# A change to a kernel

A Trainium2 kernel in raw Bass. Each change is traced through the code before it is run; then its result is given, and at the end why.

## The inputs

From the reference program:

~~~python
D_MODEL = 1024
BATCH = 1
SEQ = 512
DEPTH = 1
MIX_WIDTH = D_MODEL
CONV_WIDTH = MIX_WIDTH // 2
CONV_GROUPS = 8
CONV_K = 3
MLSTM_HEADS = 4
MLSTM_V_DIM = (MIX_WIDTH - CONV_WIDTH) // MLSTM_HEADS
MLSTM_QK_DIM = MLSTM_V_DIM // 2
CHUNK = 128
D_FF = 2816
FFN_RESIDUAL_SCALE = 0.5
EPS = 1e-6
NEG_INF = -1e30
IN_SIZES = (CONV_WIDTH, CONV_WIDTH, CONV_WIDTH,
            MLSTM_HEADS * MLSTM_QK_DIM, MLSTM_HEADS * MLSTM_QK_DIM,
            MLSTM_HEADS * MLSTM_V_DIM, MLSTM_HEADS * MLSTM_V_DIM,
            2 * MLSTM_HEADS, 2 * MLSTM_HEADS)
W_IN_COLS = sum(IN_SIZES)
N_HEADS = 16
HEAD_DIM = D_MODEL // N_HEADS
D_ATTN = N_HEADS * HEAD_DIM
BLOCK_Q = 128
SB_SCALE = HEAD_DIM ** -0.5
POOL_WINDOWS = (2, 4, 8, 16)
N_POOL_GROUPS = len(POOL_WINDOWS)
D_POOL = D_MODEL
POOL_GROUP_DIM = D_POOL // N_POOL_GROUPS
SPLITS = (D_ATTN, D_ATTN, D_ATTN, D_ATTN, D_POOL, D_POOL, D_MODEL, D_MODEL)
IN_COLS = sum(SPLITS)
_drawn_inputs = setup_inputs
def setup_inputs(seed=0):
    out = dict(first_inputs(seed))
    for name, value in second_inputs(seed + 1).items():
        if name != "x":
            out[name + "_2"] = value
    return out
def setup_inputs(seed=0):
    import zlib
    import numpy as np
    out = dict(_drawn_inputs(seed))
    spreads = {}
    factors = {'conv_b': 4.475,
     'gate_i_bias': 8.0,
     'mlstm_norm': 3.189,
     'norm_ffn2_post': 3.614,
     'norm_gain_2': 8.0,
     'b_ada_2': 8.0,
     'pool_scale_2': 8.0}
    for name, (base, spread) in spreads.items():
        noise = np.random.default_rng([zlib.crc32(name.encode()), seed]).standard_normal(out[name].shape)
        drawn = base * np.exp(spread * noise) if base else spread * noise
        out[name] = __import__('jax').numpy.asarray(drawn.astype(out[name].dtype))
    for name, factor in factors.items():
        out[name] = (out[name] * factor).astype(out[name].dtype)
    return out
~~~

## The kernel

This version passes the check below. Parts that the changes do not touch are left out, as marked.

~~~python
import concourse.bass as bass
from concourse import mybir
from contextlib import ExitStack
fp32 = mybir.dt.float32
f32r = mybir.dt.float32r
bf16 = mybir.dt.bfloat16
ALU = mybir.AluOpType
ACT = mybir.ActivationFunctionType
AX = mybir.AxisListType
P = 128
T = 512
TB = T // P
D = 1024
KD = D // P
FF = 2816
KF = FF // P
SLOT = 2048
CB = SLOT // KD
EPS = 1e-6
NEG = -1e30
ORDER = [7, 6, 4, 0, 1, 2, 3, 5]
HEADS = 4
DK = 64
DV = 128
CONV = 512
QO, KO, VO, OO, GO = 3 * CONV, 3 * CONV + 256, 3 * CONV + 512, 3 * CONV + 1024, 3 * CONV + 1536
PAIRS = 8
WINDOWS = (2, 4, 8, 16)
ZSCALE = 0.125
NFI = 2 * FF // CB
NFO = KF // 2
S_F1I = 0
S_F1O = S_F1I + NFI
S_MIX = S_F1O + NFO
S_MO = S_MIX + 12
S_F2I = S_MO + 4
S_F2O = S_F2I + NFI
S_ATT = S_F2O + NFO
S_POOL = S_ATT + 2 * PAIRS
S_FIN = S_POOL + 9
S_OUT = S_FIN + 16
S_END = S_OUT + 4
POOL_ORDER = [("u", 0), ("u", 1), ("z", 0), ("u", 2), ("z", 1), ("u", 3), ("z", 2), ("z", 3)]
# ... lines 44 to 58 stand in the diff
                    4: [("mm", 1, 0, 0), ("S", 1, 1, 0), ("div", 1, 0, 0)], 5: [("S", 1, 1, 1)], 6: [("mm", 1, 0, 1), ("S", 1, 1, 2), ("div", 1, 0, 1)],
                    7: [("S", 1, 1, 3), ("prep", 1, 1, 0)]}),
         (0, "bg", {0: [("prep", 1, 1, 1), ("weigh", 1, 1, 0)], 1: [("weigh", 1, 1, 1)], 3: [("mm", 1, 1, 0), ("div", 1, 1, 0)],
                    4: [("conv", 0)], 6: [("mm", 1, 1, 1), ("div", 1, 1, 1), ("hn", 1, 0)], 7: [("hn", 1, 1)]}),
         (1, "o", {2: [("hx", 1, 0), ("hx", 1, 1)], 6: [("hy", 1, 0)], 7: [("hy", 1, 1)]}),
         (1, "cg", {0: [("hz", 1, 0)], 1: [("hz", 1, 1)], 2: [("split", 0)], 4: [("split", 1)]}),
         (1, "hc", {}),
         (1, "bg", {0: [("conv", 1)]})]
WORK = {}
# ... lines 68 to 74 stand in the diff
ATT_PE = {0: [("Q", 0, 0), ("Q", 0, 1), ("PV", 1), ("V",)], 1: [("Q", 0, 2)], 2: [("Q", 0, 3)], 4: [("T", 0, 0), ("Q", 1, 0)],
          5: [("T", 0, 1)], 7: [("Q", 1, 1), ("T", 0, 2), ("Q", 1, 2)], 8: [("T", 0, 3)], 9: [("Q", 1, 3)],
          10: [("PV", 0), ("T", 1, 0)], 12: [("T", 1, 1)], 13: [("T", 1, 2)], 15: [("T", 1, 3)]}
ATT_ACT = {0: [("v2",), ("Q", 0, 0), ("sum", 1), ("Q", 0, 1), ("hi", 0, 0), ("V",)], 1: [("Q", 0, 2)], 2: [("Q", 0, 3), ("gah",)],
           4: [("T", 0, 0), ("hi", 0, 1), ("Q", 1, 0)], 5: [("T", 0, 1)], 7: [("T", 0, 2), ("sz",), ("Q", 1, 1)],
           8: [("T", 0, 3), ("Q", 1, 2)], 9: [("Q", 1, 3), ("k own",), ("hi", 1, 0)], 10: [("T", 1, 0), ("hi", 1, 1)],
           12: [("T", 1, 1), ("q own",), ("sum", 0)], 13: [("T", 1, 2), ("k other",)], 15: [("T", 1, 3)]}
ATT_DVE = {0: [("Q", 0, 0), ("sum", 1), ("gate",), ("Q", 0, 1), ("lo", 0, 0), ("V",)], 1: [("Q", 0, 2)],
           4: [("T", 0, 0), ("Q", 0, 3)], 5: [("T", 0, 1), ("lo", 0, 1), ("Q", 1, 0)], 7: [("T", 0, 2), ("zs",), ("Q", 1, 1)],
           8: [("T", 0, 3), ("Q", 1, 2)], 9: [("Q", 1, 3), ("gal",)], 10: [("T", 1, 0), ("lo", 1, 0)],
           12: [("T", 1, 1), ("k low",), ("sum", 0)], 13: [("T", 1, 2), ("q low",)], 15: [("T", 1, 3), ("lo", 1, 1)]}
ATT_LATE = ("PV", 1), ("sum", 1), ("gate",), ("gah",), ("gal",)
class Chain:
    def __init__(self, engine, sem):
        self.engine, self.sem, self.base, self.n, self.i, self.per = engine, sem, 0, 0, None, 0
    def enter(self, i, per, start=0):
        self.base, self.n, self.i, self.per = self.base + self.n - start * per, 0, i, per
    def leave(self, end):
        assert self.n == self.per, self.n
        self.base, self.n, self.i = self.base + end * self.per, 0, None
    def link(self, instruction):
        self.n += 1
        at = self.base + self.n
        if self.i is not None:
            at = self.i * self.per + at
        instruction.then_inc(self.sem, 1)
        self.engine.wait_ge(self.sem, at)
def program(nc, a, out):
    with ExitStack() as ctx:
        keep = ctx
        def sb(name, shape, dt=fp32, where=None):
            return (where or keep).enter_context(nc.sbuf_tensor(name, shape, dt))
        def sem(name):
            return ctx.enter_context(nc.semaphore(name))
# ... lines 109 to 120 left out
        ident = sb("ident", [P, P])
# ... lines 122 to 134 left out
        cT = sb("cT", [P, 2, TB, 64])
# ... lines 136 to 152 left out
        with ExitStack() as phase:
# ... lines 154 to 161 left out
            Mb = sb("Mb", [P, 4, T], where=phase)
            mrow = sb("mrow", [64, T], where=phase)
# ... lines 164 to 206 left out
                zb = sb("zb", [P, KD, T], where=inner)
                uS = sb("uS", [P, 2, T], where=inner)
                p1 = sb("p1", [P, 2, T], where=inner)
            mg = sb("mg", [P, KD, T], where=phase)
            sm = sb("sm", [P, 2, T], where=phase)
            sn = sb("sn", [P, 2, T], where=phase)
        sb2, m1, p2, m2, sz = tt, tt, sq, sq, h7
        pvl, v2 = acc, rstd
        ps = ctx.enter_context(nc.psum_tensor("ps", [P, 8, T], fp32))
        raw_full = [sem(f"raw_full{i}") for i in range(2)]
        hi_done, lo_done, hi_front = sem("hi_done"), sem("lo_done"), sem("hi_front")
        raw_first, hi_first, lo_first = sem("raw_first"), sem("hi_first"), sem("lo_first")
        slot_used = sem("slot_used")
        x_in, par_in = [sem(f"x_in{b}") for b in range(TB)], sem("par_in")
        gates_in = sem("gates_in")
        const_done, par_cols, par_ready = sem("const_done"), sem("par_cols"), sem("par_ready")
        xt_mm = sem("xt_mm")
        x_ready = sem("x_ready")
        x_act = sem("x_act")
        x_odd = sem("x_odd")
        sq_done, acc_step, sum_done = sem("sq_done"), sem("acc_step"), sem("sum_done")
        var_done, rstd_done, rb_done = sem("var_done"), sem("rstd_done"), sem("rb_done")
        bank_done = sem("bank_done")
        gt_done, ut_done = sem("gt_done"), sem("ut_done")
        t_done, ah_done, a_ready = sem("t_done"), sem("ah_done"), sem("a_ready")
        silu_done, hid_ready = sem("silu_done"), sem("hid_ready")
        rhi_done, rlo_done = sem("rhi_done"), sem("rlo_done")
        h7_done = sem("h7_done")
        sc_done, ada_in, ada_step, ada_mm, mod_done = sem("sc_done"), sem("ada_in"), sem("ada_step"), sem("ada_mm"), sem("mod_done")
        act_self, dve_self, pool_self = sem("act_self"), sem("dve_self"), sem("pool_self")
        gpad, gw_hi, gw_lo, gate_mm = sem("gpad"), sem("gw_hi"), sem("gw_lo"), sem("gate_mm")
        edges = sem("edges")
        z_done, abs_done, ln_done, rows_done, erow_done = sem("z_done"), sem("abs_done"), sem("ln_done"), sem("rows_done"), sem("erow_done")
# ... lines 240 to 245 stand in the diff
        att_init = sem("att_init")
        vp_done = sem("vp_done")
        pv_low, pv_sum = sem("pv_low"), sem("pv_sum")
        q_mm, sig_done, w_done, t_mm, thi_done, tlo_done = sem("q_mm"), sem("sig_done"), sem("w_done"), sem("t_mm"), sem("thi_done"), sem("tlo_done")
        v_mm, vhi_done, vlo_done, pv_mm, ga_done, gah_done, gal_done = sem("v_mm"), sem("vhi_done"), sem("vlo_done"), sem("pv_mm"), sem("ga_done"), sem("gah_done"), sem("gal_done")
        qe_done, ke_done, ve_done, sz_done, zs_done = sem("qe_done"), sem("ke_done"), sem("ve_done"), sem("sz_done"), sem("zs_done")
        u_in, zsig, zb_done, d_done, dhi_done, dlo_done = sem("u_in"), sem("zsig"), sem("zb_done"), sem("d_done"), sem("dhi_done"), sem("dlo_done")
        pw_mm, yb_t, ybh_done, ybl_done = sem("pw_mm"), sem("yb_t"), sem("ybh_done"), sem("ybl_done")
        sm_done, m_done, mg_done = sem("sm_done"), sem("m_done"), sem("mg_done")
        ot_mm, ota_done, otv_done, out_done = sem("ot_mm"), sem("ota_done"), sem("otv_done"), sem("out_done")
        vectors = [("norm_ffn1_pre", 8), ("norm_ffn1_post", 8), ("norm_mix_pre", 8), ("norm_mix_post", 8),
                   ("norm_ffn2_pre", 8), ("norm_ffn2_post", 8), ("norm_gain_2", 8), ("final_gain_2", 8),
                   ("c_2", 8), ("b_ada_2", 24), ("pool_scale_2", 8), ("conv_w", 12), ("conv_b", 4), ("mlstm_norm", 4)]
        col, n_par = {}, 0
        for name, rows in vectors:
            col[name] = n_par
            n_par += rows
        def pcol(name, k):
            return par[:, col[name] + k:col[name] + k + 1]
        def load_vectors(engine, names, loaded):
            for name, rows in names:
                at = col[name]
                engine.dma_start(par_rows[at:at + rows, :], flat(a[name]).rearrange("(r p) -> r p", p=P)).then_inc(loaded, 16)
        def flat(ap):
            n = len(ap.shape)
            letters = " ".join("abc"[:n])
            return ap if n == 1 else ap.rearrange(f"{letters} -> ({letters})")
        def wview(name):
            w = a[name]
            w = w.rearrange("o r c -> (o r) c") if len(w.shape) == 3 else w
            return w.rearrange("(k p) c -> p k c", p=P)
        W1I, W1O = wview("w_ffn1_in"), wview("w_ffn1_out")
        W2I, W2O = wview("w_ffn2_in"), wview("w_ffn2_out")
        WMI, WMO = wview("w_mix_in"), wview("w_mix_out")
        WHI, WHO = wview("w_in_2"), wview("w_out_2")
        WBA, WBB = wview("w_branch_a_2"), wview("w_branch_b_2")
        WAD = wview("w_ada_2")
        PWV = a["pool_w_2"].rearrange("o g (k p) c -> p (o g k) c", p=P)
        evacuated = {slot: (pf_done, n) for slot, n in MIX_READ.items()}
        R_F1, R_MO, R_F2, R_OUT = 0, NFO, NFO + 4, 2 * NFO + 4
        def whole(o, last, j):
            return (bank_done, 7 * o + j + 1) if j < 7 else (slot_used, last + 1)
        X_DVE = 5
        FIRST, OTHER = slice(SLOT // 2, SLOT), slice(0, SLOT // 2)
        XB = {0: 0, 1: X_DVE, 2: X_DVE + 8, 3: X_DVE + 16, 4: X_DVE + 20}
        ACC = {stage: 6 * stage - 3 * (stage > 6) for stage in range(8)}
        T_OF = {1: 0, 3: 1, 5: 2, 6: 3, 7: 4}
        OUT_ORDER = ORDER[1:] + ORDER[:1]
        OUT_ACT, OUT_DVE = [4, 1, 7], [2, 3, 5, 0, 6]
        def span(direction, b):
            return (b * P, T) if direction == 0 else (0, (b + 1) * P)
        def gc_at(i):
            return i * (i + 1) // 2 * P + i
        def wt_of(i):
            return Wt[:, i * (i + 1) // 2 * P:(i + 1) * (i + 2) // 2 * P]
# ... lines 301 to 306 stand in the diff
            for b in range(TB):
                sp.dma_start(xtok[:, b, :], a["x"][0, b * P:(b + 1) * P, :]).then_inc(x_in[b], 16)
            load_vectors(sp, vectors[9:], par_in)
            def load(n, source):
                w = raw[n % 2][:, :].rearrange("p (k c) -> p k c", k=source.shape[1])
                sp.dma_start(w, source).then_inc(raw_full[n % 2], 16)
            def load_two(n, left, right):
                w = raw[n % 2][:, :].rearrange("p (k c) -> p k c", k=KD)
                sp.dma_start(w[:, :, 0:P], left).then_inc(raw_full[n % 2], 16)
                sp.dma_start(w[:, :, P:2 * P], right).then_inc(raw_full[n % 2], 16)
            def ffn(base_in, w_in, base_out, w_out):
                if base_in:
                    sp.wait_ge(lo_done, base_in - 1)
                    load(base_in, w_in[:, :, 0:CB])
                else:
                    w = raw[0][:, :].rearrange("p (k c) -> p k c", k=KD)
                    sp.dma_start(w[:, KD // 2:KD, :], w_in[:, KD // 2:KD, 0:CB]).then_inc(raw_first, 16)
                    sp.dma_start(w[:, 0:KD // 2, :], w_in[:, 0:KD // 2, 0:CB]).then_inc(raw_full[0], 16)
                if base_in:
                    sp.wait_ge(lo_done, base_in)
                load(base_in + 1, w_in[:, :, FF:FF + CB])
                with sp.Fori(1, NFI // 2) as i:
                    gate, up = sp.snap(i * CB), sp.snap(i * CB + FF)
                    sp.wait_ge(lo_done, i * 2 + (base_in - 1))
                    load(base_in, w_in[:, :, bass.ds(gate, CB)])
                    sp.wait_ge(lo_done, i * 2 + base_in)
                    load(base_in + 1, w_in[:, :, bass.ds(up, CB)])
                with sp.Fori(0, NFO // 2) as i:
                    chunk = [sp.snap(i * 4), sp.snap(i * 4 + 2)]
                    for j in range(2):
                        sp.wait_ge(lo_done, i * 2 + (base_out + j - 1))
                        load(base_out + j, w_out[:, bass.ds(chunk[j], 2), :])
                sp.wait_ge(lo_done, base_out + NFO - 2)
                load(base_out + NFO - 1, w_out[:, 2 * (NFO - 1):2 * NFO, :])
            ffn(S_F1I, W1I, S_F1O, W1O)
            for j, (p, kind, _) in enumerate(MIXER):
# ... lines 343 to 346 left out
                else:
                    c0 = {"v": VO, "o": OO, "cg": CONV, "hc": 2 * CONV, "bg": 0}[kind] + CB * p
# ... lines 349 to 387 left out
        def _(pool):
# ... lines 389 to 391 left out
            nc.gpsimd.memset(ident[:], 0.0)
# ... lines 393 to 399 left out
            for m in (ident, identb):
# ... lines 401 to 414 left out
            def add_squares(stage):
                for j in range(1, 7):
                    pool.wait_ge(sq_done, 8 * stage + j + 1)
                    if j == 1 and stage:
                        pool.wait_ge(sum_done, stage)
                    if j > 1:
                        pool.wait_ge(acc_step, ACC[stage] + j - 1)
                    nc.gpsimd.tensor_tensor(acc[:], sq[:, 0, :] if j == 1 else acc[:], sq[:, j % 2, :], ALU.add).then_inc(acc_step, 1)
            def add_residual(stage, x_stage):
                for j, k in list(enumerate(ORDER))[1:]:
                    pool.wait_ge(t_done, 8 * T_OF[stage] + j + 1)
                    nc.gpsimd.tensor_tensor(xT[:, k, :], tt[:, j % 2, :], xT[:, k, :], ALU.add).then_inc(x_ready, 1)
            add_squares(0)
            pool.wait_ge(sc_done, 1)
            with pool.Fori(0, 3 * KD) as j:
                chain.enter(j, 3)
                pool.dma_start(ada_raw[:, :, :], WAD[:, :, bass.ds(j * P, P)]).then_inc(ada_in, 16)
                pool.wait_ge(ada_in, j * 16 + 16)
                chain.link(nc.gpsimd.tensor_tensor(ada_raw[:, :, :], ada_raw[:, :, :],
                                                   sc[:, :].unsqueeze(2).to_broadcast([P, KD, P]), ALU.mult))
                chain.link(nc.gpsimd.tensor_tensor(ada_raw[:, 0:4, :], ada_raw[:, 0:4, :], ada_raw[:, 4:8, :], ALU.add))
                chain.link(nc.gpsimd.tensor_tensor(ada_raw[:, 0:2, :], ada_raw[:, 0:2, :], ada_raw[:, 2:4, :], ALU.add))
                nc.gpsimd.tensor_tensor(ada[:, bass.ds(j * P, P)], ada_raw[:, 0, :], ada_raw[:, 1, :],
                                        ALU.add).then_inc(ada_step, 1)
                pool.wait_ge(ada_step, j + 1)
            chain.leave(3 * KD)
            pool.wait_ge(rlo_done, 2)
            nc.gpsimd.memset(gh[:].bitcast(fp32), 0.0)
            nc.gpsimd.memset(gl[:].bitcast(fp32), 0.0).then_inc(gpad, 1)
            add_residual(1, 1)
            pool.wait_ge(slot_used, S_MIX)
            nc.gpsimd.memset(ql[:].bitcast(fp32), 0.0)
            nc.gpsimd.memset(vS[:, :, :, P:P + 1], 1.0)
# ... lines 448 to 453 stand in the diff
            nc.gpsimd.memset(kl[:].bitcast(fp32), 0.0)
            for i in range(TB):
                last = nc.gpsimd.memset(Gc[:, gc_at(i + 1) - 1:gc_at(i + 1)], 1.0)
            last.then_inc(att_init, 1)
            for j in range(1, KD, 2):
                k = ORDER[j]
                pool.wait_ge(t_done, 8 * T_OF[5] + j + 1)
                nc.gpsimd.tensor_tensor(xT[:, k, :], tt[:, j % 2, :], xT[:, k, :], ALU.add).then_inc(x_odd, 1)
            add_squares(7)
        @block.scalar
        def _(act):
            chain = Chain(act, act_self)
            load_vectors(act, vectors[:9], par_in)
            def hi(n, i=0):
                step = landed[n] - landed[n - 2] if n >= 2 else 16
                act.wait_ge(raw_full[n % 2], i * step + landed[n])
                if n >= 2:
                    act.wait_ge(slot_used, i * 2 + (n - 1))
                nc.scalar.activation(wh[n % 2][:], raw[n % 2][:], ACT.Copy).then_inc(hi_done, 1)
            def squares(stage, ready, banks=False):
                for j, k in enumerate(ORDER):
                    ready(j, k)
                    if stage == 6:
                        target = sq6(j)
                    elif j >= 2:
                        act.wait_ge(acc_step, ACC[stage] + max(1, j - 2))
                    elif stage:
                        act.wait_ge(*((acc_step, ACC[stage]) if j == 0 else (sum_done, stage)))
                    if stage != 6:
                        target = sq[:, j % 2, :]
                    source = xT[:, k, :] if not banks else ps[:, k, :] if k < 7 else h7[:]
                    nc.scalar.activation(target, source, ACT.Square).then_inc(sq_done, 1)
            def root(stage):
# ... lines 487 to 549 left out
            def other_half():
                act.wait_ge(raw_full[0], landed[0])
                nc.scalar.activation(wh[0][:, OTHER], raw[0][:, OTHER], ACT.Copy).then_inc(hi_done, 1)
            scaled_hi(0, 0, "norm_ffn1_pre", between=other_half)
            hi(1)
            squares(0, lambda j, k: None)
            nc.scalar.activation(sc[:], par[:, col["c_2"]:col["c_2"] + KD], ACT.Silu).then_inc(sc_done, 1)
            act.wait_ge(const_done, 1)
            load_root(3)
            ffn(0, 0, S_F1I, S_F1O)
            act.wait_ge(gpad, 1)
            act.wait_ge(gates_in, 16 * 5)
            for q in range(4):
                last = nc.scalar.activation(gh[:, :, 32 * q:32 * q + HEADS], gw[:, :, HEADS * q:HEADS * q + HEADS], ACT.Copy)
            last.then_inc(gw_hi, 1)
            post_norm(1, 0, S_MIX - 1)
            scaled_hi(1, 1, "norm_mix_pre")
            squares(2, lambda j, k: None)
            hi(S_MIX + 1)
            def from_work(step, target, view=None):
                act.wait_ge(wk_mm, WORK[step])
                source = ps[:, 4 + WORK[step] % 2, :]
                nc.scalar.activation(target, source if view is None else view(source), ACT.Copy).then_inc(wk_free, 1)
            def mixer_step(kind, *step):
                if kind == "spread":
                    root(2)
                elif kind == "rows" and step[0] == 0:
                    act.wait_ge(zr_done, 1)
                    nc.scalar.activation(zrow, zrow, ACT.Identity, bias=gbias[:]).then_inc(z_done, 1)
                    act.wait_ge(abs_done, 1)
                    chain.link(nc.scalar.activation(lrow, lrow, ACT.Exp))
                    nc.scalar.activation(lrow, lrow, ACT.Ln, bias=1.0).then_inc(ln_done, 1)
                elif kind == "rows" and step[0] == 2:
                    act.wait_ge(rows_done, 1)
# ... lines 584 to 592 stand in the diff
                elif kind == "vt":
                    act.wait_ge(u_mm, 4 * step[0])
                    from_work((kind, *step), vS[:, step[1], :, 0:P], lambda s: s.rearrange("p (b d) -> p b d", d=P))
                elif kind == "prep":
                    p, h, d = step
                    u, row = 4 * p + 2 * h + d, 32 * d + 2 * p + h
                    if u >= 2:
                        act.wait_ge(u_mm, u - 1)
                    act.wait_ge(dg_done, u + 1)
                    for b in range(TB):
                        bias = cT[:, 0, b, row:row + 1]
                        t0, t1 = ((b + 1) * P, T) if d == 0 else (0, b * P)
                        if t1 > t0:
                            nc.scalar.activation(E[:, u % 2, b, t0:t1], Mb[:, 2 * h + d, t0:t1], ACT.Exp, bias=bias, scale=-1.0)
                        last = nc.scalar.activation(E[:, u % 2, b, b * P:(b + 1) * P], dg[:, b, :], ACT.Exp, bias=bias)
                    last.then_inc(E_done, 1)
                elif kind == "hn":
                    head = 2 * step[0] + step[1]
                    act.wait_ge(hr_done, head + 1)
                    nc.scalar.activation(h4[:, head, :], h4[:, head, :], ACT.Sqrt).then_inc(hsr_done, 1)
                elif kind == "hy":
                    from_work((kind, *step), tt[:, step[1], :])
                elif kind == "split":
                    unit = MIX_OUT[step[0]]
                    act.wait_ge(u_mm, 8)
                    act.wait_ge(*(evacuated[0, "bg"] if step[0] == 0 else (y_done, 2)))
                    nc.scalar.activation(yh[:, step[0], :, :], y_unit[unit], ACT.Copy).then_inc(rhi_done, 1)
            for n, (p, what, during) in enumerate(MIXER):
                b = 2 * (n % 2)
                for k in range(KD):
                    if k == 3 and n and MIXER[n - 1][1] != "qk":
                        hi(S_MIX + n + 1)
                    for step in during.get(k, ()):
                        mixer_step(*step)
                if what == "qk":
                    hi(S_MIX + n + 2)
                    act.wait_ge(*evacuated[p, what])
                    for h in range(2):
                        last = nc.scalar.activation(k2m[HALF[h], h, :], kS[HALF[h], :], ACT.Copy)
                        nc.scalar.activation(q2m[HALF[h], h, :], qS[HALF[h], :], ACT.Copy)
                    last = nc.scalar.activation(q2m[HALF[1], 0, :], qS[HALF[0], :], ACT.Copy)
                    last = nc.scalar.activation(q2m[HALF[0], 1, :], qS[HALF[1], :], ACT.Copy)
                    last.then_inc(qk_hi, 1)
                elif what == "o":
                    act.wait_ge(*evacuated[p, what])
                    nc.scalar.activation(sgo[:, 2 * p:2 * p + 2, :], sgo[:, 2 * p:2 * p + 2, :], ACT.Sigmoid).then_inc(so_done, 1)
# ... lines 639 to 821 left out
        def _(dve):
# ... lines 823 to 895 left out
            def ffn(f, stage, base_in, base_out):
                r2 = rstd[:].unsqueeze(1).to_broadcast([P, 2, T])
# ... lines 898 to 931 left out
            for j, k in enumerate(ORDER[:X_DVE]):
                dve.wait_ge(xt_mm, j + 1)
                nc.vector.tensor_copy(xT[:, k, :], ps[:, k, :]).then_inc(x_ready, 1)
                if j == 1:
                    dve.wait_ge(xt_mm, KD + 1)
                    chain.link(nc.vector.tensor_copy(par[:, 0:n_par], ps[:, 7, 0:n_par]))
                    for name in ("norm_ffn1_post", "norm_ffn2_post"):
                        cols = par[:, col[name]:col[name] + KD]
                        last = nc.vector.tensor_scalar(cols, cols, 0.5, None, ALU.mult)
# ... lines 941 to 950 left out
            for q in range(4):
                cols = slice(32 * q, 32 * q + HEADS)
                last = nc.vector.tensor_tensor(gl[:, :, cols], gw[:, :, HEADS * q:HEADS * q + HEADS],
                                               gh[:, :, cols].bitcast(fp32), ALU.subtract)
            last.then_inc(gw_lo, 1)
            post_norm(1, 0, S_MIX - 1, "norm_ffn1_post", 1, after=lambda j: scaled_lo(j, 1, "norm_mix_pre"))
            lo(S_MIX + 1)
            def mixer_step(kind, *step):
                if kind == "ada" and step[0] == 7:
                    dve.wait_ge(ada_mm, 1)
                    chain.link(nc.vector.tensor_tensor(mod[:], ps[:, 7, 0:24], par[:, col["b_ada_2"]:col["b_ada_2"] + 24], ALU.add))
                    chain.link(nc.vector.tensor_scalar(gmod[:], mod[:, 8:16], 1.0, None, ALU.add))
                    nc.vector.tensor_tensor(gmod[:], gmod[:], par[:, col["norm_gain_2"]:col["norm_gain_2"] + 8], ALU.mult).then_inc(mod_done, 1)
                elif kind == "spread":
                    variance(2, 4)
                    chain.link(nc.vector.tensor_copy(rstd[:], ps[:, 4, :]))
                    chain.link(nc.vector.tensor_tensor(rsq, rstd[:], rstd[:], ALU.mult))
                elif kind == "rows" and step[0] == 0:
                    dve.wait_ge(gate_mm, 1)
                    nc.vector.tensor_tensor(zrow, ps[:, 6, :], rstd[:], ALU.mult).then_inc(zr_done, 1)
                    dve.wait_ge(z_done, 1)
                    nc.vector.scalar_tensor_tensor(lrow, zrow, -1.0, zrow, ALU.mult, ALU.min).then_inc(abs_done, 1)
                elif kind == "rows" and step[0] == 1:
                    dve.wait_ge(ln_done, 1)
                    chain.link(nc.vector.scalar_tensor_tensor(frow, zrow[64:128, :], 0.0, lrow[64:128, :], ALU.min, ALU.subtract))
                    f, r = slice(0, 32), slice(32, 64)
                    zeros = zero1[0:32, :].to_broadcast([32, T])
                    zeros_r = zero1[32:64, :].to_broadcast([32, T])
                    nc.vector.tensor_tensor_scan(brow[f, :], frow[f, :], zeros, 0.0, ALU.add, ALU.add)
                    chain.link(nc.vector.tensor_tensor_scan(brow[r, ::-1], frow[r, ::-1], zeros_r, 0.0, ALU.add, ALU.add))
                    chain.link(nc.vector.tensor_tensor(crow, zrow[0:64, :], brow, ALU.subtract))
                    nc.vector.tensor_tensor_scan(mrow[f, :], crow[f, :], crow[f, :], NEG, ALU.max, ALU.max)
                    chain.link(nc.vector.tensor_tensor_scan(mrow[r, ::-1], crow[r, ::-1], crow[r, ::-1], NEG, ALU.max, ALU.max))
                    chain.link(nc.vector.scalar_tensor_tensor(erow[:], brow, -1.0, mrow[:], ALU.mult, ALU.subtract))
                    nc.vector.tensor_scalar(erow[:], erow[:], 88.0, None, ALU.min).then_inc(rows_done, 1)
# ... lines 986 to 992 stand in the diff
                                                   mask[:].unsqueeze(1).to_broadcast([P, TB, P]), ALU.mult, ALU.add).then_inc(dg_done, 1)
                elif kind == "weigh":
                    p, h, d = step
                    u = 4 * p + 2 * h + d
                    dve.wait_ge(E_done, u + 1)
                    dve.wait_ge(wk_free, WORK["S", p, h, TB - 1])
                    for b in range(TB):
                        t0, t1 = span(d, b)
                        last = nc.vector.tensor_tensor(E[:, u % 2, b, t0:t1], E[:, u % 2, b, t0:t1], Sx[:, b, t0:t1], ALU.mult)
                    last.then_inc(p_ready, 1)
                elif kind == "div":
                    p, h, d = step
                    u, row = 4 * p + 2 * h + d, 32 * d + 2 * p + h
                    dve.wait_ge(u_mm, u + 1)
                    blocks = ps[:, 6:8, 0:2 * (DV + 1)].rearrange("p w (b d) -> p w b d", d=DV + 1)
                    den, numer = blocks[:, :, :, DV], blocks[:, :, :, 0:DV]
                    each = d4[:].unsqueeze(3).to_broadcast([P, 2, 2, DV])
                    chain.link(nc.vector.tensor_tensor(d4[:], den, cT[:, 1, :, row].rearrange("p (w b) -> p w b", w=2), ALU.max))
                    chain.link(nc.vector.scalar_tensor_tensor(d4[:], den, -1.0, d4[:], ALU.mult, ALU.max))
                    chain.link(nc.vector.reciprocal(d4[:], d4[:]))
                    target = hs[:, h, :].rearrange("p (w b d) -> p w b d", w=2, d=DV)
                    if d == 0:
                        nc.vector.tensor_tensor(target, numer, each, ALU.mult).then_inc(h_done, 1)
                    else:
                        chain.link(nc.vector.tensor_tensor(dt_[:].rearrange("p (w b d) -> p w b d", w=2, d=DV), numer, each, ALU.mult))
                        nc.vector.tensor_tensor(hs[:, h, :], hs[:, h, :], dt_[:], ALU.add).then_inc(h_done, 1)
                    dve.wait_ge(h_done, u + 1)
                elif kind == "hn":
                    p, h = step
                    mean = h4[:, 2 * p + h, :]
                    chain.link(nc.vector.tensor_tensor(dt_[:], hs[:, h, :], hs[:, h, :], ALU.mult))
                    chain.link(nc.vector.tensor_reduce(mean, dt_[:].rearrange("p (b d) -> p b d", d=DV), AX.X, ALU.add))
                    chain.link(nc.vector.tensor_scalar(mean, mean, 1.0 / DV, EPS, ALU.mult, ALU.add))
                    nc.vector.reciprocal(mean, mean).then_inc(hr_done, 1)
                elif kind == "hx":
# ... lines 1028 to 1031 left out
                    nc.vector.tensor_tensor(target, target, h4[:, head, :].unsqueeze(2).to_broadcast([P, TB, DV]), ALU.mult).then_inc(hn_done, 1)
                elif kind == "hz":
                    p, h = step
                    head = 2 * p + h
                    dve.wait_ge(wk_free, WORK["hy", p, h])
# ... lines 1037 to 1039 left out
                elif kind == "conv":
                    p = step[0]
                    dve.wait_ge(*evacuated[p, "hc"])
                    dve.wait_ge(wk_free, WORK["S", 1, 1, TB - 1])
# ... lines 1044 to 1051 left out
                    chain.link(nc.vector.tensor_tensor(ct[:], ct[:], rstd[:].unsqueeze(1).to_broadcast([P, 2, T]), ALU.mult))
# ... lines 1053 to 1057 left out
            for n, (p, what, during) in enumerate(MIXER):
# ... lines 1059 to 1065 left out
                sums, r2 = ps[:, b:b + 2, :], rstd[:].unsqueeze(1).to_broadcast([P, 2, T])
                if what == "qk":
                    if p:
                        dve.wait_ge(wk_free, WORK["S", 0, 1, TB - 1])
# ... lines 1070 to 1079 left out
                elif what == "v":
                    if p:
                        dve.wait_ge(wk_free, WORK["vt", 0, 1])
# ... lines 1083 to 1085 left out
                elif what == "cg":
                    if p:
                        dve.wait_ge(*evacuated[0, "hc"])
                    nc.vector.tensor_tensor(cgS[:], sums, rsq.unsqueeze(1).to_broadcast([P, 2, T]), ALU.mult).then_inc(pf_done, 1)
                elif what == "hc":
                    dve.wait_ge(*evacuated[p, "cg"])
# ... lines 1092 to 1111 left out
            def att_step(step, r):
                kind, h = step[0], step[1] if len(step) > 1 else 0
                if kind == "Q":
# ... lines 1115 to 1118 left out
                    chain.link(nc.vector.tensor_tensor_scan(Gc[:, at:at + n][:, ::-1], g1[:, idx % 2, 0:n][:, ::-1],
                                                            zero1[:].to_broadcast([P, n]), 1.0, ALU.mult, ALU.add))
# ... lines 1121 to 1202 left out
            def pooled(g):
# ... lines 1204 to 1212 left out
                chain.link(nc.vector.tensor_tensor(target[:, :, 0:w], source[:, :, 0:w],
                                                   invc[:, g, 0:w].unsqueeze(1).to_broadcast([P, 2, w]), ALU.mult))
# ... lines 1215 to 1307 left out
            for n in OUT_DVE:
                dve.wait_ge(ot_mm, n + 1)
                k = OUT_ORDER[n]
                nc.vector.tensor_tensor(outS[:, :, k * P:(k + 1) * P], ps[:, k, :].rearrange("p (b d) -> p b d", d=P),
                                        r4[:].unsqueeze(2).to_broadcast([P, TB, P]), ALU.mult).then_inc(otv_done, 1)
        @block.tensor
        def _(pe):
# ... lines 1315 to 1374 left out
            def spread(stage, bank):
                pe.wait_ge(rstd_done, stage + 1)
                for b in range(TB):
                    last = nc.tensor.transpose(ps[:, bank, b * P:(b + 1) * P], r4[:, b:b + 1].to_broadcast([P, P]), ident[:])
# ... lines 1379 to 1416 left out
            for b in range(TB):
                pe.wait_ge(x_in[b], 16)
                for k in ORDER:
                    last = nc.tensor.transpose(ps[:, k, b * P:(b + 1) * P], xtok[:, b, k * P:(k + 1) * P], ident[:])
                    if b == TB - 1:
                        last.then_inc(xt_mm, 1)
            pe.wait_ge(par_in, 16 * len(vectors))
            pe.wait_ge(x_ready, 1)
            nc.tensor.transpose(ps[:, 7, 0:n_par], par_rows[0:n_par, :], ident[0:n_par, 0:n_par]).then_inc(xt_mm, 1)
            ffn(0, 0, 0, S_F1I, S_F1O, 0)
            def use_work(*step):
                if WORK[step] > 2:
                    pe.wait_ge(wk_free, WORK[step] - 2)
                return ps[:, 4 + WORK[step] % 2, :]
            def mixer_step(kind, *step):
                if kind == "gates":
                    pe.wait_ge(gw_lo, 1)
                    pe.wait_ge(t_done, 8 * T_OF[1] + 2)
                    for j, k in enumerate(ORDER):
                        pe.wait_ge(a_ready, 8 * 1 + j + 1)
                        last = three(ps[:, 6, :], (gh[:, k, :], gl[:, k, :]), (ah[:, k, :], al[:, k, :]), j == 0, j == KD - 1)
                    last.then_inc(gate_mm, 1)
                elif kind == "ada":
                    pe.wait_ge(ada_step, 3 * KD)
                    for j in range(3 * step[0], 3 * step[0] + 3):
                        last = nc.tensor.matmul(ps[:, 7, j:j + 1], ada[:, j * P:(j + 1) * P], ones[:, 0:1], start=True, stop=True)
                    if step[0] == 7:
                        last.then_inc(ada_mm, 1)
                elif kind == "sums":
                    sums(2, 4)
                elif kind == "spread":
                    spread(2, 4)
                elif kind == "cols":
                    pe.wait_ge(erow_done, 1)
                    bank = use_work(kind)
                    for w, source in enumerate((crow, erow)):
                        for b in range(TB):
# ... lines 1454 to 1465 stand in the diff
                    pe.wait_ge(edges, 1)
                    bank, at = use_work(kind, *step), slice(b * P, (b + 1) * P)
                    nc.tensor.matmul(bank, k2m[:, h, at], q2m[:, h, :], start=True, stop=False)
                    nc.tensor.matmul(bank, k2m[:, h, at], ql[:, h, :], start=False, stop=True).then_inc(wk_mm, 1)
                elif kind == "vt":
                    p, h = step
                    pe.wait_ge(*evacuated[p, "v"])
                    bank = use_work(kind, *step)
                    for b in range(TB):
                        last = nc.tensor.transpose(bank[:, b * P:(b + 1) * P], vT[:, h, b * P:(b + 1) * P], ident[:])
                    last.then_inc(wk_mm, 1)
                elif kind == "mm":
                    p, h, d = step
                    u = 4 * p + 2 * h + d
                    pe.wait_ge(p_ready, u + 1)
                    pe.wait_ge(wk_free, WORK["vt", p, h])
                    pe.wait_ge(mod_done, 1)
                    pe.wait_ge(h_done, u)
                    pe.wait_ge(edges, 1)
                    for w in range(2):
                        seen = [(t, b) for t in (2 * w, 2 * w + 1) for b in (range(t + 1) if d == 0 else range(t, TB))]
                        for j, (t, b) in enumerate(seen):
                            at = (t - 2 * w) * (DV + 1)
                            last = nc.tensor.matmul(ps[:, 6 + w, at:at + DV + 1], E[:, u % 2, b, t * P:(t + 1) * P], vS[:, h, b, :],
                                                    start=j == 0, stop=j == len(seen) - 1)
                    last.then_inc(u_mm, 1)
                elif kind == "hy":
                    p, h = step
                    pe.wait_ge(hn_done, 2 * p + h + 1)
                    bank = use_work(kind, *step)
                    for b in range(TB):
                        last = nc.tensor.transpose(bank[:, b * P:(b + 1) * P], hs[:, h, b * P:(b + 1) * P], ident[:])
                    last.then_inc(wk_mm, 1)
# ... lines 1499 to 1505 left out
            def free(c):
                if c == 4:
                    pe.wait_ge(wk_free, len(WORK))
# ... lines 1509 to 1531 left out
            def att_step(step, r):
# ... lines 1533 to 1544 left out
                elif kind == "V":
                    pe.wait_ge(ve_done, r + 1)
                    pe.wait_ge(tlo_done, r * 8)
                    for b in range(TB):
                        last = nc.tensor.transpose(ps[:, 6, b * P:(b + 1) * P], v2[:, b * P:(b + 1) * P], ident[:])
                    last.then_inc(v_mm, 1)
                elif kind == "T":
# ... lines 1552 to 1558 left out
                    for b in range(i + 1):
                        last = nc.tensor.transpose(ps[:, 6, b * P:(b + 1) * P], wt_of(i)[:, b * P:(b + 1) * P], ident[:])
# ... lines 1561 to 1640 left out
            def turn(j):
                k = ORDER[j]
                pe.wait_ge(t_done, 8 * T_OF[7] + j + 1)
                for b in range(TB):
                    source = h7[:, b * P:(b + 1) * P] if k == 7 else tt[:, j % 2, b * P:(b + 1) * P]
                    last = nc.tensor.transpose(ps[:, k, b * P:(b + 1) * P], source, ident[:])
# ... lines 1647 to 1650 left out
def kernel(**inputs):
# ... lines 1652 to 1657 left out
    for name, value in inputs.items():
        value = np.ascontiguousarray(value)
        arrays["in_" + name] = value
        aps[name] = nc.dram_tensor("in_" + name, value.shape, m.dt.from_np(value.dtype), kind="ExternalInput").ap()
    out = nc.dram_tensor("out_0", (1, T, D), m.dt.float32, kind="ExternalOutput").ap()
    program(nc, aps, out)
    return run(nc, [arrays], core_ids=[0]).results[0]["out_0"]
~~~

## The check

Each version is built for the chip and then run in the instruction-level simulator with its race detector on. The run must end, and the outputs must be finite and agree with the reference within bounds. A version can fail by a data race, a semaphore race, a deadlock, NaN or inf, wrong values, a read of memory that it has not written, or a refusal by the build. The simulator fills memory that was never written with NaN and refuses most reads of bytes that still belong to an earlier tile.

## Change 1, to the kernel above

~~~diff
--- before.py
+++ after.py
@@ -44,15 +44,15 @@
 MIXER = [(0, "qk", {0: [("gates",), ("ada", 0)], 1: [("ada", 1)], 2: [("ada", 2)], 3: [("ada", 3)], 4: [("ada", 4), ("sums",)],
                     5: [("ada", 5)], 6: [("ada", 6), ("spread",)], 7: [("ada", 7), ("rows", 0)]}),
          (0, "v", {3: [("rows", 1)]}),
-         (0, "cg", {1: [("S", 0, 0, 0), ("S", 0, 0, 1)], 2: [("S", 0, 0, 2), ("S", 0, 0, 3), ("rows", 2)], 3: [("bc", 0, 0)],
-                    4: [("bc", 0, 1)], 5: [("cols",), ("bc", 0, 2)], 6: [("bc", 0, 3), ("prep", 0, 0, 0)],
+         (0, "cg", {1: [("S", 0, 0, 0), ("S", 0, 0, 1)], 2: [("S", 0, 0, 2), ("S", 0, 0, 3), ("rows", 2)],
+                    5: [("cols",)], 6: [("prep", 0, 0, 0)],
                     7: [("vt", 0, 0), ("vt", 0, 1), ("prep", 0, 0, 1), ("weigh", 0, 0, 0)]}),
          (0, "o", {0: [("weigh", 0, 0, 1)], 2: [("mm", 0, 0, 0), ("div", 0, 0, 0)], 3: [("S", 0, 1, 0)],
                    4: [("mm", 0, 0, 1), ("S", 0, 1, 1), ("div", 0, 0, 1)], 5: [("S", 0, 1, 2), ("prep", 0, 1, 0)], 6: [("S", 0, 1, 3)],
                    7: [("prep", 0, 1, 1), ("weigh", 0, 1, 0)]}),
          (1, "qk", {0: [("weigh", 0, 1, 1)], 2: [("mm", 0, 1, 0), ("div", 0, 1, 0)], 4: [("mm", 0, 1, 1), ("div", 0, 1, 1)],
-                    5: [("bc", 1, 0), ("hn", 0, 0)], 6: [("bc", 1, 1), ("hn", 0, 1)], 7: [("bc", 1, 2)]}),
-         (1, "v", {0: [("bc", 1, 3), ("hx", 0, 0), ("hx", 0, 1)], 5: [("S", 1, 0, 0), ("S", 1, 0, 1)],
+                    5: [("hn", 0, 0)], 6: [("hn", 0, 1)]}),
+         (1, "v", {0: [("hx", 0, 0), ("hx", 0, 1)], 5: [("S", 1, 0, 0), ("S", 1, 0, 1)],
                    6: [("S", 1, 0, 2), ("hy", 0, 0), ("prep", 1, 0, 0)],
                    7: [("S", 1, 0, 3), ("hy", 0, 1), ("prep", 1, 0, 1)]}),
          (0, "hc", {0: [("weigh", 1, 0, 0), ("weigh", 1, 0, 1)], 1: [("hz", 0, 0), ("hz", 0, 1)], 2: [("vt", 1, 0), ("vt", 1, 1)],
@@ -68,7 +68,7 @@
 for _, _, during in MIXER:
     for k in sorted(during):
         for step in during[k]:
-            if step[0] in ("S", "cols", "bc", "vt", "hy"):
+            if step[0] in ("S", "cols", "vt", "hy"):
                 WORK[step] = len(WORK) + 1
 MIX_OUT = (0, 2, 3, 1)
 MIX_READ = {entry[:2]: n + 1 for n, entry in enumerate(MIXER)}
@@ -240,6 +240,8 @@
         wk_mm, wk_free = sem("wk_mm"), sem("wk_free")
         pf_done, so_done = sem("pf_done"), sem("so_done")
         zr_done, qk_hi, qk_lo = sem("zr_done"), sem("qk_hi"), sem("qk_lo")
+        row_out = sem("row_out")
+        row_in = [sem(f"row_in{u}") for u in range(4)]
         dg_done, E_done, p_ready = sem("dg_done"), sem("E_done"), sem("p_ready")
         u_mm, h_done, hr_done, hsr_done, hn_done = sem("u_mm"), sem("h_done"), sem("hr_done"), sem("hsr_done"), sem("hn_done")
         y_done = sem("y_done")
@@ -301,6 +303,7 @@
         HALF = slice(0, DK), slice(DK, 2 * DK)
         def sq6(j):
             return hid[:, j, :]
+        spare = nc.dram_tensor("spare", (64, T), fp32, kind="Internal").ap()
         block = ctx.enter_context(nc.Block())
         @block.sync
         def _(sp):
@@ -448,6 +451,15 @@
             nc.gpsimd.memset(ux[:, :, 0:1], 0.0)
             nc.gpsimd.memset(ux[:, :, T + 1:T + 2], 0.0).then_inc(edges, 1)
             add_squares(2)
+            pool.wait_ge(rows_done, 1)
+            pool.dma_start(spare[:, :], mrow[:, :]).then_inc(row_out, 16)
+            pool.wait_ge(row_out, 16)
+            for p in range(2):
+                for u in range(4):
+                    if p:
+                        pool.wait_ge(E_done, u + 1)
+                    row = 32 * (u % 2) + 2 * p + u // 2
+                    pool.dma_start(Mb[:, u, :], spare[row:row + 1, :].partition_broadcast(P)).then_inc(row_in[u], 16)
             add_residual(3, 2)
             pool.wait_ge(slot_used, S_ATT)
             nc.gpsimd.memset(vph[:].bitcast(fp32), 0.0)
@@ -584,9 +596,6 @@
                     nc.scalar.activation(erow[:], erow[:], ACT.Exp).then_inc(erow_done, 1)
                 elif kind == "cols":
                     from_work(("cols",), cT[:], lambda s: s.rearrange("p (w b r) -> p w b r", b=TB, r=64))
-                elif kind == "bc":
-                    act.wait_ge(p_ready, 4 * step[0])
-                    from_work((kind, *step), Mb[:, step[1], :])
                 elif kind == "S":
                     act.wait_ge(p_ready, 4 * step[0] + 2 * step[1])
                     from_work((kind, *step), Sx[:, step[2], :])
@@ -986,7 +995,7 @@
                 elif kind == "prep":
                     p, h, d = step
                     u = 4 * p + 2 * h + d
-                    dve.wait_ge(wk_free, WORK["bc", p, 2 * h + d])
+                    dve.wait_ge(row_in[2 * h + d], 16 * (p + 1))
                     dve.wait_ge(E_done, u)
                     mask = (maskF, maskB)[d]
                     nc.vector.scalar_tensor_tensor(dg, Mb[:, 2 * h + d, :].rearrange("p (b t) -> p b t", t=P), -1.0,
@@ -1454,12 +1463,6 @@
                             at = (w * TB + b) * 64
                             last = nc.tensor.transpose(bank[:, at:at + 64], source[:, b * P:(b + 1) * P], ident[0:64, 0:64])
                     last.then_inc(wk_mm, 1)
-                elif kind == "bc":
-                    p, u = step
-                    pe.wait_ge(rows_done, 1)
-                    row = 32 * (u % 2) + 2 * p + u // 2
-                    nc.tensor.matmul(use_work(kind, *step), ident[0:64, row:row + 1].to_broadcast([64, P]), mrow[:],
-                                     start=True, stop=True).then_inc(wk_mm, 1)
                 elif kind == "S":
                     p, h, b = step
                     pe.wait_ge(qk_lo, p + 1)
~~~

### Trace

**Step 1. Inventory, in diff order.**
- `MIXER`: the eight `("bc", p, u)` steps go. `("cols",)` at n=2, k=5 is now followed directly by `("prep", 0, 0, 0)` at k=6.
- `WORK`: `"bc"` leaves the kind list, so every later work number, and bank `4 + WORK % 2`, shifts.
- New semaphores `row_out` and `row_in[0..3]`.
- New Internal DRAM tensor `spare`, (64, 512) fp32.
- Pool: after `add_squares(2)`, `mrow` is stored to `spare`, then eight broadcast loads go into `Mb[:, u, :]`.
- ACT: the `bc` branch goes, with `act.wait_ge(p_ready, 4 * step[0])` and its `wk_mm` wait.
- DVE `prep`: the wait on `wk_free` becomes `dve.wait_ge(row_in[2 * h + d], 16 * (p + 1))`.
- PE: the `bc` branch goes, with its `rows_done` and `use_work` waits.

**Step 2. Store of `mrow`.** `mrow` is written by two scans, on rows 0:32 and 32:64, so all 64 rows are filled. The second scan is linked, and `erow` follows before `.then_inc(rows_done, 1)`. Pool waits `rows_done` 1, so the DMA reads finished bytes. ACT's later in-place `Exp` touches `erow`, not `mrow`. DRAM and SBUF are both legal DMA ends.

**Step 3. Do the loads see the stored rows?** The Trainium skill's DMA page says that one queue does not order a read after an earlier DMA's write; only the full completion count does. `pool.wait_ge(row_out, 16)` stands between, with a single increment of 16 on `row_out`. That closes it.
Rows: p=0 gives u=0..3 → 0, 32, 1, 33; p=1 gives 2, 34, 3, 35. The deleted matmul selected the same rows. Each destination element is named once, and the repeated source is permitted.

**Step 4. Second-round writes of `Mb`.** Could the p=1 load of `Mb[:, 0, :]` overtake a p=0 reader? The readers are DVE's `dg` instruction and ACT's off-diagonal `Exp`. ACT waits `dg_done` u+1, then its last activation posts `E_done`. Pool waits `E_done` u+1: 1 for u=0, 4 for u=3. Both readers are behind that.
`row_in[u]` reaches 16, then 32. The second DMA is issued only after `E_done` u+1, itself behind the DVE wait for 16, so two DMAs never share the count in flight. DVE's p=1 waits ask for 32. ACT's own `Mb` reads follow through `dg_done`.

**Step 5. Does Pool block anything?** After `add_squares(2)` Pool's next old work is `add_residual(3, 2)`, which waits for `t_done` of a later stage. `rows_done` needs the stage 2 sums, which precede it on Pool. `E_done` 4 comes from prep (0,1,1) at n=3, k=7, which needs only first-round loads. The p=1 loads are needed from n=5, k=6. No cycle appears.

**Step 6. Work numbers by hand.**
Before: S 1–4, bc(0,0) 5, bc(0,1) 6, cols 7, bc(0,2) 8, bc(0,3) 9, vt 10 and 11.
After: S 1–4, cols 5, vt 6 and 7, then S(0,1,·).
PE and ACT walk the same list. `cols` uses bank 5 after `wk_free` 3; vt(0,0) uses bank 4 after 4; vt(0,1) uses bank 5 after 5. `free(4)` uses `len(WORK)`, which is recomputed. Bank reuse holds.

**Step 7. What went with the removed ACT waits?** `cols` on ACT is `from_work(("cols",), cT[:], ...)`: one activation writing `cT`, posting `wk_free`. The next ACT step is prep (0,0,0), whose bias is `cT[:, 0, b, row:row + 1]`, with u=0 and row=0. Is the read ordered after the write's completion?

In the old code ACT ran bc(0,3) between them, waiting `wk_mm` 9. PE issued work 9 only after `wk_free` 9−2 = 7, which is the `cols` evacuation itself. ACT therefore passed its `wk_mm` 9 wait only once the `cT` write had completed.

In the new code prep (0,0,0) executes:
- `if u >= 2`: not taken.
- `act.wait_ge(dg_done, u + 1)`, that is 1.
- Then `Exp` with `bias=cT[:, 0, 0, 0:1]` over `E[:, 0, 0, 128:512]`.

**Step 8. Does `dg_done` 1 imply the `cT` write?** It comes from DVE's prep, behind `row_in[0]` ≥ 16 and `E_done` ≥ 0, the latter empty. `row_in[0]` follows `row_out` and `rows_done` 1. `rows_done` is posted on DVE before ACT's `rows` 2 step, hence before `erow_done`, which PE needs for the `cols` transposes. That whole path lies upstream of `cols`.

Could another wait bring it in? ACT's `hi(S_MIX + n + 1)` runs at k=3, before `cols`; at n=2 nothing else of ACT stands at k=5 or k=6. The printed prep on DVE no longer waits on `wk_free`. Lines 1059 to 1065 of the DVE loop head are left out, and no printed line there can be cited for a `cols` wait.

So the `cT` write and the bias read are adjacent ACT instructions, with no wait that covers the write. The queue is FIFO, but issue order is not completion: the Trainium skill's VectorE page reports a ScalarE accumulator output read stale as the next op's `scale` without a semaphore. This kernel likewise puts a link between `Exp` and `Ln` on `lrow`.

**Step 9. Correction on scope, and remaining readers.** The exposure is only prep (0,0,0). Prep (0,0,1) at k=7 follows vt(0,1), work 7, issued after `wk_free` 5 = `cols`; ACT waits `wk_mm` 7. Later preps inherit that. DVE's `div` reads `cT[:, 1]` behind `u_mm`, and `mm` waits `wk_free` 6. Those hold.
For the removed `p_ready` 4 wait, S(1,0,·) carries its own `p_ready` 4 before writing `Sx`. PE's lost `rows_done` wait is covered for `cols` by `erow_done`.

**Step 10. Weighing.** The DMA path, its counts and its rows hold; the numbering and banks hold. One fault remains: ACT writes `cT` in `cols` and reads it as bias in prep (0,0,0) with nothing ordering completion. It needs no unlucky schedule, since the ordering edge is absent in the program. A race detector that asks for a wait on same-engine read-after-write should report it before any output is compared. The forecast is a data race on `cT`; doubt remains over the omitted loop head and over how strictly same-engine pairs are judged.

Verdict before the run: it fails with a data race (chance of passing: 12 in 100).

### Result

The version failed with a data race.

~~~text
RaceCondition: Single-core race (core 0)
READ(cT) without proper synchronization with prior op WRITE(cT) which is Activation instruction #138, but this READ is only synchronized with Activation instructions through #137.
Prior Instruction I-812 : ACT Activation wait:S[wk_mm]>=5 out=[dt.float32@cT_set:[[512, 128], [1, 512]]] in=[dt.float32@ps_set+2560:[[4096, 128], [1, 512]], 0, 1, 0] func=ActivationFunctionType.Copy  update:S[wk_free]++1
Current Instruction I-814 : ACT Activation wait:S[dg_done]>=1 out=[dt.float32@E_set+128:[[4096, 128], [1, 384]]] in=[dt.float32@Mb_set+128:[[2048, 128], [1, 384]], dt.float32@cT_set:[[512, 128], [1, 1]], -1, 0] func=ActivationFunctionType.Exp 
~~~

## Trying a fix

Step 7 found it: I-812, ACT #138, is the cols Copy (wait wk_mm 5) writing cT, and I-814 is the first Exp of prep (0,0,0), whose dg_done 1 covers ACT only through #137. ACT needs a wait on the Copy's own wk_free increment, number 5.

~~~diff
--- before.py
+++ after.py
@@ -597,4 +597,5 @@
                 elif kind == "cols":
                     from_work(("cols",), cT[:], lambda s: s.rearrange("p (w b r) -> p w b r", b=TB, r=64))
+                    act.wait_ge(wk_free, WORK[("cols",)])
                 elif kind == "S":
                     act.wait_ge(p_ready, 4 * step[0] + 2 * step[1])
~~~

ACT now passes cols only after the Copy has posted wk_free 5, so every bias read of cT follows the write. Works 1 to 5 are all posted earlier on ACT and vt follows the wait, so the count is exact and no cycle arises. The remaining risk is a second fault in the new row_out, row_in or E_done ordering, which the early stop would have hidden; the counts traced give no sign of one. Chance of passing: 85 in 100.

The patched version passed the check.

The pass confirms that one wait on the `cols` Copy's own increment is enough for this check; the patched version was not run on a chip. It cures the fault and keeps every line of the change. The same wait could stand in `prep`, after the `dg_done` wait. Neither DMA count nor row choice needed a mend.

## Why change 1 failed

A read must wait for the write's completion even when both are on one engine; the checker applies this rule here. The removed `("bc", 0, 3)` supplied that wait through PE. The Trainium skill's VectorE page backs the rule with a ScalarE accumulator output read stale as the next op's `scale`. The case here is a plain activation output read as `bias`, so harm on a chip is inferred from that one and not shown by this run.

The trace in hindsight. The trace's forecast was right, and steps 7 and 8 decided it. One sentence of step 8 is false: "That whole path lies upstream of `cols`." Only the part up to `rows_done` does; `row_out`, `row_in[0]` and DVE's prep branch off there and run beside `cols`. The conclusion of the step stands. Step 1 is also wrong that the bank `4 + WORK % 2` shifts: `cols` moves down by 2, the works from `vt` to before the second `bc` group by 4 and the later ones by 8, so every remaining step keeps its bank.

Step 8 left open the loop head in lines 1059 to 1065, and step 10 the strictness on same-engine pairs. The message settles both: nothing there ordered the read, and the checker does judge two ACT instructions. Step 9's limit to prep (0,0,0) agrees with the patched version passing, although a wait placed right after the `cT` write covers every later ACT reader and so does not test that limit.

To carry over. When a change deletes a step together with its cross-engine wait, check whether that wait also ordered a neighbouring write and read on the same engine, here a `cT` copy and the next activation's `bias`.
